# A change to a kernel

A Trainium2 kernel in raw Bass for eight cores. Each change is traced through the code before it is run; then its result is given, and at the end why.

## The inputs

From the reference program:

~~~python
D_MODEL = 1024
BATCH = 1
SEQ = 1024
DEPTH = 1
DEC_BATCH = 8
DEC_SEQ = 1
PAST_LEN = 2048
PAGE_SIZE = 128
SSM_EXPAND = 2
D_INNER = SSM_EXPAND * D_MODEL
SSM_HEAD_DIM = 64
SSM_HEADS = D_INNER // SSM_HEAD_DIM
SSM_GROUPS = 4
SSM_HPG = SSM_HEADS // SSM_GROUPS
D_STATE = 128
CONV_W = 4
CONV_DIM = D_INNER + 2 * SSM_GROUPS * D_STATE
SSD_CHUNK = 128
SB_HEAD_DIM = 64
SB_HEADS = D_MODEL // SB_HEAD_DIM
SB_KV_HEADS = 4
SB_REP = SB_HEADS // SB_KV_HEADS
SB_Q_BLOCK = 128
SB_SCALE = SB_HEAD_DIM ** -0.5
SB_BIAS_INIT = -7.0
D_FF = 4 * D_MODEL
DEEPNORM_ALPHA = (2.0 * DEPTH) ** 0.25
DEEPNORM_BETA = (8.0 * DEPTH) ** -0.25
LN_EPS = 1e-5
RMS_EPS = 1e-5
IN_SIZES = (D_INNER, CONV_DIM, SSM_HEADS, SB_HEADS * SB_HEAD_DIM,
            SB_KV_HEADS * SB_HEAD_DIM, SB_KV_HEADS * SB_HEAD_DIM, 2 * D_MODEL)
IN_DIM = sum(IN_SIZES)
IN_SPLITS = tuple(int(s) for s in np.cumsum(IN_SIZES)[:-1])
kernel_name = "hybrid_ssd_stickbreak_deepnorm_step"
~~~

The reference program's inputs, by name, type and shape, before any split over the cores:

~~~text
x_prompt: float32 [1, 1024, 1024]
x_sample: float32 [8, 1, 1024]
cache_k: float32 [1, 160, 128, 4, 64]
cache_v: float32 [1, 160, 128, 4, 64]
state_ssm: float32 [1, 8, 32, 64, 128]
state_conv: float32 [1, 8, 3, 3072]
page_table: int32 [8, 16]
w_in: float32 [1, 1024, 8736]
conv_w: float32 [1, 4, 3072]
conv_b: float32 [1, 3072]
dt_bias: float32 [1, 32]
a_log: float32 [1, 32]
d_skip: float32 [1, 32]
ssm_norm_w: float32 [1, 2048]
w_ssm_br: float32 [1, 2048, 1024]
w_attn_br: float32 [1, 1024, 1024]
sb_logit_bias: float32 [1, 16]
w_out: float32 [1, 1024, 1024]
ln1_g: float32 [1, 1024]
ln1_b: float32 [1, 1024]
w_up: float32 [1, 1024, 4096]
w_down: float32 [1, 4096, 1024]
ln2_g: float32 [1, 1024]
ln2_b: float32 [1, 1024]
~~~

## The kernel

This version passes the check below. Parts that the changes do not touch are left out, as marked.

~~~python
from contextlib import ExitStack
import numpy as np
import concourse.bass as bass
from concourse import mybir
F32 = mybir.dt.float32
F32R = mybir.dt.float32r
I32 = mybir.dt.int32
ACT = mybir.ActivationFunctionType
ALU = mybir.AluOpType
AX_X = mybir.AxisListType.X
NCORES = 8
D = 1024
SEQ = 1024
NDEC = 8
KT = D // 128
OWN = SEQ // NCORES
OWN0 = SEQ - OWN
NT = SEQ + 2
W = OWN + 1
NCH = SEQ // 128
HALF = NCH // 2
D_INNER = 2048
XT = D_INNER // 128
HEADS = 32
GROUPS = 4
CONV_DIM = D_INNER + 2 * GROUPS * 128
CT = CONV_DIM // 128
SB_HEADS = 16
HD = 64
PAST = 2048
COL_DT = D_INNER + CONV_DIM
PAGES = 16
N_POOL = 160
D_FF = 4096
UPT = D_FF // 128
SCALE = HD ** -0.5
ALPHA = 2.0 ** 0.25
EPS = 1e-5
FAR = 1e30
NPIECE = NT // 3
PIECES = [(n * NPIECE, (n + 1) * NPIECE) for n in range(3)]
RAWLEN = 3 + SEQ + 4
ACCLEN = RAWLEN - 3
CW = 4 + W
RAWC = 3 + OWN + 4
ACCC = RAWC - 3
NTAIL = 7
U_DT = 0
U_B = U_DT + 1
U_Q = U_B + GROUPS
U_K = U_Q + KT
U_V = U_K + 2
U_C = U_V + 2
U_SLOT = U_C + GROUPS
U_GATE = U_SLOT + 2 * XT
U_ATT = U_GATE + 2 * KT
U_SSM = U_ATT + KT
U_OUT = U_SSM + 2 * KT
U_UP = U_OUT + KT
U_DOWN = U_UP + UPT
N_UNIT = U_DOWN + 4 * KT
SPLIT = ([U_B + n for n in range(GROUPS)] + [U_K, U_K + 1, U_V, U_V + 1]
         + [U_SLOT + 2 * t + 1 for t in range(XT)])
PACED = [U_B + 2, U_B + 3, U_K + 1, U_V, U_V + 1]
KEY_PACE = [(U_B + 2, 0), (U_B + 2, 1), (U_B + 2, 2), (U_B + 3, 0), (U_B + 3, 1), (U_B + 3, 2), (U_Q, 2)]
VALUE_PACE = [(U_K + 1, 0), (U_K + 1, 1), (U_K + 1, 2), (U_V, 0), (U_V, 1), (U_V, 2), (U_V + 1, 0)]
LOADS = ([n for n in range(U_Q)] + [U_K] + [n for n in range(U_Q, U_K)] + [n for n in range(U_K + 1, N_UNIT)])
RING = 5
SETS = 2
BLOCK = 256
BLOCKS = SEQ // BLOCK
WARM, BRIDGE = 28, 4
FIRST_W = 2
MORE = (2 * KT * NT - (UPT + 2 * KT) * W) // (KT * 128)
O_GATE, O_ATT, O_SSM, O_OUT, O_UP = 0, 2 * KT, 3 * KT, 4 * KT, 5 * KT
O_DOWN = O_UP + UPT
OBANKS = 5
FIRST = 4
FOLD = 3
ADDED = 12
CENTRE = ((0, 2), (2, 4), (4, 5))
BY_VECTOR = (2, 5)
BY_SCALAR = tuple(n for n in range(KT) if n not in BY_VECTOR)
C_ID, C_TRI, C_KEEP, C_FAR, C_ONE, C_LIVE, C_ROW = 0, 128, 256, 384, 512, 640, 650
C_SEL, C_SELJ, C_LATER, C_FOLD, C_END = 651, 779, 795, 923, 939
def build(nc):
    def din(name, shape, dt=F32):
        return nc.dram_tensor(name, shape, dt, kind="ExternalInput").ap()
    def dout(name, shape):
        return nc.dram_tensor(name, shape, F32, kind="ExternalOutput").ap()
    x_in = din("x", [128, KT, NT])
    xo_in = din("xown_in", [128, KT, CW])
    w_in = din("w", [N_UNIT - 1, 128, KT * 128])
    wdt_in = din("wdt", [128, KT, HEADS])
    cst_in = din("cst", [128, C_END])
    convp_in = din("convp", [128, CT, 8])
    headp_in = din("headp", [128, 2])
    colp_in = din("colp", [128, 3 * 16 + 4 * KT])
    sbd_in = din("sbd", [128, 1])
    pages_in = din("pages", [128, PAGES], I32)
    cache_k = din("cache_k", [N_POOL * 128, 256])
    cache_v = din("cache_v", [N_POOL * 128, 256])
    h0_in = din("h0", [128, XT, 128])
    y_out = dout("y", [128, KT, W])
    kv_out = dout("kv", [128, 4, W])
    hl_out = dout("hl", [XT, 128, 128])
    tail_out = dout("tail", [128, CT, NTAIL])
    hd_out = dout("hd", [128, XT, 128])
    cum_scr = nc.dram_tensor("cum_scr", [HEADS, OWN], F32, kind="Internal").ap()
    with ExitStack() as ctx:
        def sb(name, shape, dt=F32):
            return ctx.enter_context(nc.sbuf_tensor(name, shape, dt))
        def sem(name):
            return ctx.enter_context(nc.semaphore(name))
        def next_at():
            return -(-nc.sbuf_base // 32) * 32
        x_at = next_at()
        xh = sb("xh", [128, KT, NT], F32R)
        xl = sb("xl", [128, KT, NT], F32R)
        late = nc.alloc_sbuf_tensor_at("late", [128, 2 * KT * NT], F32, offset=x_at)
        xo = sb("xo", [128, KT, CW])
        ring = sb("ring", [128, RING, KT, 128])
        wh = sb("wh", [128, SETS, KT, 128], F32R)
        wl = sb("wl", [128, SETS, KT, 128], F32R)
        cst = sb("cst_sb", [128, C_END])
        convp = sb("convp_sb", [128, CT, 8])
        headp = sb("headp_sb", [128, 2])
        colp = sb("colp_sb", [128, 3 * 16 + 4 * KT])
        sbd = sb("sbd_sb", [128, 1])
        ptab = sb("ptab", [128, PAGES], I32)
        pidx = sb("pidx", [128, PAGES], I32)
        kT_at = next_at()
        kT_v = sb("kT_v", [128, 2 * NT])
        vtok_at = next_at()
        vtok = sb("vtok", [128, NCH, 256])
        spare = nc.alloc_sbuf_tensor_at("spare", [128, 2, KT, 128], F32R, offset=vtok_at)
        bown = sb("bown", [128, GROUPS, W])
        cown = sb("cown", [128, GROUPS, ACCC])
        btok = sb("btok", [128, NCH, GROUPS * 128])
        qT = sb("qT", [128, KT, W])
        aT = qT
        hT_v = sb("hT_v", [128, XT * W])
        big_at = next_at()
        big = sb("big", [128, 4608])
        qsplit = nc.alloc_sbuf_tensor_at("qsplit", [128, 2, OWN], F32R, offset=kT_at)
        ksplit = nc.alloc_sbuf_tensor_at("ksplit", [128, 2, SEQ], F32R, offset=big_at + 4 * 2560)
        raw = sb("raw", [128, RAWLEN + 1])
        xs = sb("xs", [128, ACCLEN])
        xown = sb("xown", [128, 2, W])
        work = sb("work", [128, 4 * 1024 + 256])
        hst = sb("hst", [128, 2, 128])
# ... lines 152 to 161 left out
        PS = ctx.enter_context(nc.psum_tensor("PS", [128, 8, 512], F32))
        def cut(base, off, *shape):
            n = int(np.prod(shape))
            v = base[:, off:off + n]
            if len(shape) == 2:
                v = v.rearrange("p (a b) -> p a b", a=shape[0])
            elif len(shape) == 3:
                v = v.rearrange("p (a b c) -> p a b c", a=shape[0], b=shape[1])
            return v
# ... lines 171 to 175 left out
        lnp = colp[:, 48:48 + 4 * KT].rearrange("p (a n) -> p a n", a=4)
        kT = cut(kT_v, 0, 2, NT)
        hT = cut(hT_v, 0, XT, W)
        vT = cut(hT_v, 0, 2, NT)
        xin_a, xin_b = cut(work, 0, 4, NT), cut(big, 0, 4, NT)
        xin = [xin_a[:, k, :] for k in range(4)] + [xin_b[:, k, :] for k in range(4)]
        kst = cut(vtok[:, :, :].rearrange("p c n -> p (c n)"), 0, 4, 512)
        page = cut(big, 0, PAGES, 256)
        cbm = cut(big, 0, GROUPS, 128)
        M = cut(big, 512, 2, 2, 128)
        CE = cut(big, 1024, 2, 2, 128)
# ... lines 187 to 190 left out
        after = small[:, 49:50]
# ... lines 192 to 211 left out
        more = [cut(late, (UPT + 2 * KT) * W + KT * 128 * n, KT, 128) for n in range(MORE)]
        s_x = [sem(f"s_x{k}") for k in range(KT)]
        s_w = [sem(f"s_w{n}") for n in range(RING + MORE)]
        s_first, s_scaled, s_folded = sem("s_first"), sem("s_scaled"), sem("s_folded")
        s_cst, s_convp, s_par = sem("s_cst"), sem("s_convp"), sem("s_par")
        s_own, s_xo = sem("s_own"), sem("s_xo")
        s_xh, s_xl, s_wh, s_wl = sem("s_xh"), sem("s_xl"), sem("s_wh"), sem("s_wl")
        s_ptab, s_pidx = sem("s_ptab"), sem("s_pidx")
        s_kpg, s_vpg, s_pace = sem("s_kpg"), sem("s_vpg"), sem("s_pace")
# ... lines 221 to 248 left out
        s_rms, s_rmsq, s_gs = sem("s_rms"), sem("s_rmsq"), sem("s_gs")
        s_hid, s_yr = sem("s_hid"), sem("s_yr")
        s_mean, s_ctr, s_sqs, s_var, s_std, s_rstd, s_nd, s_ln_even, s_ln_odd, s_acc = (
            sem("s_mean"), sem("s_ctr"), sem("s_sqs"), sem("s_var"), sem("s_std"), sem("s_rstd"), sem("s_nd"),
            sem("s_ln_even"), sem("s_ln_odd"), sem("s_acc"))
        block = ctx.enter_context(nc.Block())
        place, loads, before = {}, {}, {}
        for i, u in enumerate(LOADS):
            n = (u - U_GATE) % len(s_w)
            further = u >= U_GATE and n >= RING
            at = n if further else (U_GATE + n if u >= U_GATE else i) % RING
            earlier = [v for v in LOADS[:i] if place[v] == at]
            place[u] = at
            loads[u] = len(earlier) + 1
            before[u] = earlier[-1] if earlier else U_GATE - 1 if further else None
        def tile_at(u):
            return ring[:, place[u]] if place[u] < RING else more[place[u] - RING]
        def split_at(u):
            i = SPLIT.index(u)
            return (spare[:, 0], spare[:, 1]) if u == U_B + 2 else (wh[:, i % SETS], wl[:, i % SETS])
        def split_done(u):
            return SPLIT.index(u) + 2
        def set_user(u):
            i = SPLIT.index(u)
            if u == U_B + 2 or i < SETS:
                return None
            return U_B if u == U_K else SPLIT[i - SETS]
        def loaded(u):
            return s_w[place[u]], 16 * loads[u]
        def evacuated(o):
            if o < O_ATT:
                return s_gev, o + 1
            if o < O_UP:
                return s_bev, o - O_ATT + 1
            if o < O_DOWN:
                return s_uev, o - O_UP + 1
            return s_dev, o - O_DOWN + 1
        def normed(l, n):
            if n in BY_VECTOR:
                return s_ln_odd, len(BY_VECTOR) * l + BY_VECTOR.index(n) + 1
            return s_ln_even, len(BY_SCALAR) * l + BY_SCALAR.index(n) + 1
        @block.sync
        def _(sp):
            def load(u):
                old = before[u]
                if old in SPLIT and place[u] < RING:
                    sp.wait_ge(s_wl, split_done(old))
                elif old is not None:
                    sp.wait_ge(s_unit, old + 1)
                sp.dma_start(tile_at(u).rearrange("p k n -> p (k n)"), w_in[u - 1]).then_inc(s_w[place[u]], 16)
            def load_cum(t):
                if t >= 2:
                    sp.wait_ge(s_y, t - 1)
                else:
                    sp.wait_ge(s_odc, 4)
                    sp.wait_ge(s_cumw, 16)
                sp.dma_start(CE[:, t % 2].rearrange("p h l -> p (h l)"),
                              cum_scr[2 * t:2 * t + 2].rearrange("h l -> (h l)").rearrange("(o n) -> o n", o=1)
                              .to_broadcast([128, 2 * OWN])).then_inc(s_cumr[t % 2], 16)
            for k in range(KT):
                sp.dma_start(xin[k], x_in[:, k, :]).then_inc(s_x[k], 16)
            sp.dma_start(headp[:, :], headp_in).then_inc(s_par, 16)
            sp.dma_start(colp[:, :], colp_in).then_inc(s_par, 16)
            sp.dma_start(sbd[:, :], sbd_in).then_inc(s_par, 16)
            sp.dma_start(convp[:, :, :], convp_in).then_inc(s_convp, 16)
            load(U_B + 2)
            sp.dma_start(cst[:, :], cst_in).then_inc(s_cst, 16)
            load(U_B + 3)
            sp.dma_start(xo[:, :, :], xo_in).then_inc(s_xo, 16)
            for u in LOADS[RING:]:
                load(u)
                t, odd = divmod(u - U_SLOT - RING - 1, 2)
                if not odd and 0 <= t < XT:
                    load_cum(t)
                if u == U_SLOT + 2:
                    sp.wait_ge(s_kv, 4)
                    sp.dma_start(kv_out[:, 0:2, :], kT[:, :, OWN0:OWN0 + W]).then_inc(s_out, 16)
                    sp.dma_start(kv_out[:, 2:4, :], vT[:, :, OWN0:OWN0 + W]).then_inc(s_out, 16)
            sp.wait_ge(s_tail, CT)
            sp.dma_start(tail_out, tail[:, :, :]).then_inc(s_out, 16)
            for lo in range(0, KT, 2):
                hi = lo + 2
                sp.wait_ge(*normed(1, hi - 2))
                sp.wait_ge(*normed(1, hi - 1))
                sp.dma_start(y_out[:, lo:hi, :], res[:, lo:hi, :]).then_inc(s_out, 16)
            sp.wait_ge(s_out, 16 * 7)
            for n in range(4):
                sp.wait_ge(s_hdo[n], 16 * (XT // 4))
            sp.wait_ge(s_hlo, 16 * XT)
        @block.tensor
        def _(pe):
            mm, tr = nc.tensor.matmul, nc.tensor.transpose
            def passes(out, u, k, hi, lo, start, stop):
                w_hi, w_lo = (w[:, k, :] for w in split_at(u))
                mm(out, w_hi, hi, start=start, stop=False)
                mm(out, w_hi, lo, start=False, stop=False)
                return mm(out, w_lo, hi, start=False, stop=stop)
            def all_tokens(u, b0, between=()):
                paced = u in PACED
                pe.wait_ge(s_wl, split_done(u))
                order = [(k, n) for n in range(3) for k in range(KT)]
                for i, (k, n) in enumerate(order):
                    lo, hi = PIECES[n]
                    op = passes(PS[:, b0 + n, 0:NPIECE], u, k, xh[:, k, lo:hi], xl[:, k, lo:hi], k == 0,
                                k == KT - 1)
                    if i == len(order) - 1:
                        op.then_inc(s_unit, 1)
                    elif paced and k == KT - 1:
                        op.then_inc(s_pace, 1)
                    for f in between:
                        f(i)
            def weights(u):
                pe.wait_ge(*loaded(u))
                return tile_at(u)
            def own_tokens(u, out, before=0):
                w = weights(u)
                for k in range(KT):
                    op = mm(out, w[:, k, :], xo[:, k, 4 - before:CW], start=(k == 0), stop=(k == KT - 1))
                op.then_inc(s_unit, 1)
            def turn_tokens(src, b0):
                for c in range(NCH):
                    op = tr(PS[:, b0 + c // 4, 128 * (c % 4):128 * (c % 4) + 128], src[:, 128 * c:128 * c + 128], ident)
                return op
            def step_of_unit(u, b0, k):
                for n, (lo, hi) in enumerate(PIECES):
                    op = passes(PS[:, b0 + n, 0:NPIECE], u, k, xh[:, k, lo:hi], xl[:, k, lo:hi], k == 0,
                                k == KT - 1)
                if k == KT - 1:
                    op.then_inc(s_unit, 1)
            def step_of_dt(k):
                for b in range(BLOCKS):
                    rows = 32 * (BLOCKS - 1 - b)
                    op = mm(PS[rows:rows + HEADS, 6, 0:BLOCK + 2], wdt[:, k, :], xin[k][:, BLOCK * b:BLOCK * b + BLOCK + 2],
                            start=(k == 0), stop=(k == KT - 1))
                if k == KT - 1:
                    op.then_inc(s_unit, 1)
            pe.wait_ge(s_init, 1)
            def zeros(count):
                for _ in range(count):
                    mm(PS[:, 7, 0:128], sqacc[:, 0:128], sqacc[:, 0:128], start=True, stop=True)
            zeros(WARM)
            pe.wait_ge(s_w[0], 16)
            for k in range(KT + 3):
                if k < KT:
                    pe.wait_ge(s_x[k], 16)
                    step_of_dt(k)
                    if k == 0:
                        zeros(BRIDGE)
                for n in range(2):
                    lag = 1 + 2 * n
                    if n == 0 and k == lag:
                        pe.wait_ge(s_wl, 1)
                    if k == lag + (FIRST_W if n == 0 else 0):
                        pe.wait_ge(s_wl, split_done(U_B + n))
                    if 0 <= k - lag < KT:
                        pe.wait_ge(s_xl, k - lag + 1)
                        step_of_unit(U_B + n, 3 - 3 * n, k - lag)
            def turn_b(j):
                if j == 0:
                    pe.wait_ge(s_cst, 16)
                pe.wait_ge(s_silu, j + 1)
                if j:
                    pe.wait_ge(s_btok, j)
                turn_tokens(xs, 6).then_inc(s_btr, 1)
            def between_b2(i):
                if i == 11:
                    pe.wait_ge(s_dt, 1)
                    turn_b(0)
            def between_b3(i):
                if i == 6:
                    turn_b(1)
# ... lines 420 to 437 left out
            def turn_dt():
                pe.wait_ge(s_dt, 16)
                pe.wait_ge(s_btok, 4)
                for j in range(2):
                    tr(PS[:, 6, 128 * j:128 * j + 128], dte[:, 128 * j:128 * j + 128], ident)
                tr(PS[:, 6, 256:288], dtr[0:HEADS, 128:256], ident[0:HEADS, 0:HEADS])
                tr(PS[:, 6, 288:320], dtu[0:HEADS, 128:256], ident[0:HEADS, 0:HEADS])
                for n in range(2):
                    op = mm(PS[:, 6, 320 + 16 * n:336 + 16 * n], sel, dtl[0:HEADS, 16 * n:16 * n + 16], start=True, stop=True)
                op.then_inc(s_dtT, 1)
            def key_scores(c):
                pe.wait_ge(s_kst, 4 * c + 4)
                for jb in range(4):
                    op = mm(PS[96 - 32 * jb:128 - 32 * jb, 3, :], qbd[:, c, :], kst[:, jb, :], start=(c == 0), stop=(c == 1))
                op.then_inc(s_zmm, 1)
# ... lines 453 to 470 left out
            def between_keys(i):
                if i == 1:
                    turn_dt()
                elif i % 2 == 1 and 3 <= i < 21:
                    key_step(i // 2 - 1)
# ... lines 476 to 506 left out
            Y, PV, SIN, SOWN = (PS[:, 7, 128 * n:128 * n + 128] for n in range(4))
# ... lines 508 to 519 left out
            def turn_weights(t):
                pe.wait_ge(s_we, t + 1)
                turn_tokens(zb, 5).then_inc(s_wtr, 1)
# ... lines 523 to 551 left out
            def turn_x(t):
                pe.wait_ge(s_silu, GROUPS + t + 1)
                pe.wait_ge(s_wtc, t + 1)
                turn_tokens(xs, 5).then_inc(s_xtr, 1)
            def state(t):
                g = t // (XT // GROUPS)
                pe.wait_ge(s_xw, 2 * t + 2)
                pe.wait_ge(s_pvc, t + 1)
                if t:
                    pe.wait_ge(s_y1, t)
                for c in range(NCH):
                    op = mm(SIN if c < NCH - 1 else SOWN, btok[:, c, 128 * g:128 * g + 128], xw[:, 128 * c:128 * c + 128],
                            start=(c in (0, NCH - 1)), stop=(c >= NCH - 2))
                op.then_inc(s_st, 1)
            def slot_zero_b0():
                turn_tokens(vT[:, 1, :], 3).then_inc(s_vtr, 1)
# ... lines 568 to 578 left out
            for t in range(XT):
# ... lines 580 to 609 left out
                if t:
                    state(t - 1)
            def out_units(o, us, src, ready=None):
                if o >= OBANKS:
                    pe.wait_ge(*evacuated(o - OBANKS))
                for n, u in enumerate(us):
                    w = weights(u)
                    for k in range(KT):
                        i = KT * n + k
                        if ready is not None:
                            pe.wait_ge(*ready(i))
                        op = mm(PS[:, o % OBANKS, 0:W], w[:, k, :], src[:, i, :], start=(i == 0),
                                stop=(i == KT * len(us) - 1))
                    op.then_inc(s_unit, 1)
# ... lines 624 to 673 left out
                sums(0, O_OUT, n)
            def unit_of_scaled(n):
                pe.wait_ge(*evacuated(O_UP + n - OBANKS))
                w = weights(U_UP + n)
                for k in range(KT):
                    if n == 0:
                        pe.wait_ge(s_scaled, k + 2)
                    op = mm(PS[:, (O_UP + n) % OBANKS, 0:W + 2], w[:, k, :], scaled[:, k, :], start=(k == 0), stop=(k == KT - 1))
                op.then_inc(s_unit, 1)
            for n in range(FOLD):
                unit_of_scaled(n)
            for n in range(FOLD, UPT):
                out_units(O_UP + n, [U_UP + n], res, (lambda i: normed(0, i)) if n == FOLD else None)
            for n in range(KT):
                out_units(O_DOWN + n, [U_DOWN + 4 * n + p for p in range(4)], hid,
                          (lambda i: (s_hid, i + 1)) if n == 0 else None)
                sums(1, O_DOWN, n)
        @block.scalar
        def _(act):
            def fn(out, in_, f, **kw):
                return nc.scalar.activation(out, in_, f, **kw)
            def split_w(u):
                i = SPLIT.index(u)
                act.wait_ge(*loaded(u))
                if set_user(u) is not None:
                    act.wait_ge(s_unit, set_user(u) + 1)
                nc.scalar.copy(split_at(u)[0], tile_at(u)).then_inc(s_wh, 1)
            def split_x(k):
                act.wait_ge(s_x[k], 16)
                nc.scalar.copy(xh[:, k, :], xin[k]).then_inc(s_xh, 1)
            def keep_raw(i, ct, b0):
                if i:
                    act.wait_ge(s_conv, 4 * i)
                    act.wait_ge(s_tail, i if i <= GROUPS else i + GROUPS)
                nc.scalar.copy(raw[:, 3:3 + 2 * NPIECE].rearrange("p (a b) -> p a b", a=2), PS[:, b0:b0 + 2, 0:NPIECE])
                nc.scalar.copy(raw[:, 3 + 2 * NPIECE:3 + SEQ], PS[:, b0 + 2, 0:SEQ - 2 * NPIECE])
                nc.scalar.copy(raw[:, 3 + SEQ:6 + SEQ], convp[:, ct, 5:8])
                nc.scalar.copy(raw[:, RAWLEN - 1:RAWLEN], PS[:, b0 + 2, SEQ - 2 * NPIECE:SEQ + 1 - 2 * NPIECE]).then_inc(s_raw, 1)
            def first_tap(i, ct):
                act.wait_ge(s_raw, i + 1)
                if 0 < i <= GROUPS:
                    act.wait_ge(s_btr, i)
                elif i:
                    act.wait_ge(s_xtr, i - GROUPS)
                else:
                    act.wait_ge(s_init, 3)
                fn(xs[:, :], raw[:, 0:ACCLEN], ACT.Identity, bias=convp[:, ct, 4:5], scale=convp[:, ct, 0:1]).then_inc(s_conv, 1)
            def conv_silu(i, own):
                act.wait_ge(s_conv, 4 * i + 4)
                fn(own[:, 0:OWN], xs[:, OWN0:SEQ], ACT.Silu)
                fn(own[:, OWN:OWN + 1], xs[:, ACCLEN - 1:ACCLEN], ACT.Silu).then_inc(s_own, 1)
                act.wait_ge(s_own, i + 1)
                fn(xs[:, :], xs[:, :], ACT.Silu).then_inc(s_silu, 1)
            def keep_all(n, dst, b0):
                act.wait_ge(s_unit, U_K + n + 1)
                nc.scalar.copy(dst.rearrange("p (a b) -> p a b", a=3), PS[:, b0:b0 + 3, 0:NPIECE]).then_inc(s_kv, 1)
            def load(u):
                act.dma_start(tile_at(u).rearrange("p k n -> p (k n)"), w_in[u - 1]).then_inc(s_w[place[u]], 16)
            first = tile_at(U_B).rearrange("p k n -> p (k n)")
            cut_at = FIRST_W * 128
            act.dma_start(wdt, wdt_in).then_inc(s_w[0], 16)
            act.dma_start(first[:, 0:cut_at], w_in[U_B - 1, :, 0:cut_at]).then_inc(s_first, 16)
            act.dma_start(first[:, cut_at:], w_in[U_B - 1, :, cut_at:]).then_inc(s_w[place[U_B]], 16)
            load(U_B + 1)
            def split_first():
                act.wait_ge(s_first, 16)
                nc.scalar.copy(split_at(U_B)[0][:, 0:FIRST_W], tile_at(U_B)[:, 0:FIRST_W]).then_inc(s_wh, 1)
            def split_rest():
                act.wait_ge(*loaded(U_B))
                nc.scalar.copy(split_at(U_B)[0][:, FIRST_W:], tile_at(U_B)[:, FIRST_W:]).then_inc(s_wh, 1)
            split_first()
            for k in range(KT):
                split_x(k)
                if k == 1:
                    split_rest()
                if k == 2:
                    split_w(U_B + 1)
            act.wait_ge(s_par, 48)
            fn(headp[:, 1:2], headp[:, 1:2], ACT.Exp).then_inc(s_dta, 1)
            split_w(U_B + 2)
            act.wait_ge(s_convp, 16)
            act.wait_ge(s_unit, U_B + 1)
            keep_raw(0, 16, 3)
            first_tap(0, 16)
            act.wait_ge(s_dt, 1)
            fn(dte, dtr, ACT.Abs).then_inc(s_dta, 1)
            act.wait_ge(s_dta, 2)
            fn(dte, dte, ACT.Exp, scale=-1.0).then_inc(s_dta, 1)
            split_w(U_B + 3)
            conv_silu(0, bown[:, 0, :])
            keep_raw(1, 17, 0)
            first_tap(1, 17)
            act.preload_act_table_set("natural_log_exp_and_others")
            act.wait_ge(s_dt, 2)
            fn(dtl, dtu, ACT.Ln).then_inc(s_dta, 1)
            act.wait_ge(s_dta, 4)
            act.wait_ge(s_dt, 3)
            fn(dtu, dtl, ACT.Exp, scale=-1.0).then_inc(s_dta, 1)
            conv_silu(1, bown[:, 1, :])
            act.wait_ge(s_unit, U_B + 3)
            keep_raw(2, 18, 3)
            first_tap(2, 18)
            split_w(U_K)
            conv_silu(2, bown[:, 2, :])
            act.wait_ge(s_unit, U_B + 4)
            keep_raw(3, 19, 0)
            first_tap(3, 19)
            def decay_to_own():
                act.wait_ge(s_dt, 13)
                fn(dte[:, 0:BLOCK], dtv[:, 1:BLOCK + 1], ACT.Exp, bias=after).then_inc(s_dta, 1)
                act.wait_ge(s_dta, 6)
                fn(dte[0:HEADS, 128:256], dtu[0:HEADS, 128:256], ACT.Exp, bias=dtu[0:HEADS, 255:256], scale=-1.0).then_inc(s_dta, 1)
                fn(dtl[0:HEADS, BLOCK:BLOCK + 1], dtl[0:HEADS, BLOCK:BLOCK + 1], ACT.Exp).then_inc(s_dta, 1)
            def keep_q(n):
                act.wait_ge(s_unit, U_Q + n + 1)
                nc.scalar.copy(qT[:, n, :], PS[:, 3 + n % 3, 0:W]).then_inc(s_qev, 1)
            for n in range(4):
                if n == 3:
                    decay_to_own()
                keep_q(n)
            conv_silu(3, bown[:, 3, :])
            for n in range(4, KT):
                keep_q(n)
                if n == KT - 2:
                    split_w(U_K + 1)
            act.wait_ge(s_dtT, 2)
            act.wait_ge(s_cumw, 16)
            act.wait_ge(s_zmm, 2)
            fn(zd, PS[:, 3, :], ACT.Identity, bias=sbd[:, :], scale=SCALE).then_inc(s_zev, 1)
            fn(ld, PS[:, 3, :], ACT.Abs, bias=sbd[:, :], scale=SCALE).then_inc(s_zev, 1)
            act.preload_act_table_set("natural_log_exp_and_others")
# ... lines 805 to 827 left out
            def attention_exp(t):
                act.wait_ge(s_sub, t + 1)
                fn(zb, zb, ACT.Exp).then_inc(s_we, 1)
# ... lines 831 to 850 left out
            def keep_weights(t):
                act.wait_ge(s_wtr, t + 1)
                if t:
                    act.wait_ge(s_pv, t)
                nc.scalar.copy(wts, PS[:, 5:7, :].rearrange("p a b -> p (a b)")).then_inc(s_wtc, 1)
            def split_keys(c):
                if c == 0:
                    act.wait_ge(s_od, 1)
                    act.wait_ge(s_kv, 1)
                else:
                    act.wait_ge(s_sc, XT // 2)
                nc.scalar.copy(ksplit[:, 0, :], kT[:, c, 0:SEQ]).then_inc(s_kh, 1)
            def split_queries(n):
                if n == 0:
                    act.wait_ge(s_kl, 1)
                    act.wait_ge(s_out, 32)
                    act.wait_ge(s_qev, 1)
                else:
                    act.wait_ge(s_sc, 2 * n)
                nc.scalar.copy(qsplit[:, 0, :], qT[:, n, 0:OWN]).then_inc(s_qh, 1)
            def store_state(t):
                act.wait_ge(s_pd, 4 * t + 4)
                act.dma_start(hd_out[:, t, :], h0[:, t % 4, :]).then_inc(s_hdo[t % 4], 16)
            def load_state(t):
                if t >= 4:
                    act.wait_ge(s_hdo[t % 4], 16 * (t // 4))
                act.dma_start(h0[:, t % 4, :], h0_in[:, t, :]).then_inc(s_h0in[t % 4], 16)
            def decay_exp(t):
                act.wait_ge(s_seg, 2 * t + 2)
                fn(M[:, t % 2], M[:, t % 2], ACT.Exp)
                fn(CE[:, t % 2], CE[:, t % 2], ACT.Exp).then_inc(s_ceexp, 1)
            def slot_silu(t):
                if t >= 2:
                    act.wait_ge(s_y1, t - 1)
                    act.wait_ge(s_yd, t - 1)
                conv_silu(GROUPS + t, xown[:, t % 2, :])
# ... lines 887 to 911 left out
                    slot_silu(t - 1)
                act.wait_ge(s_zg, t + 1)
                fn(hT[:, t, :], hT[:, t, :], ACT.Silu).then_inc(s_zs, 1)
                act.preload_act_table_set("natural_log_exp_and_others")
                attention_softplus(t)
                if t % 2 and t + 1 < XT:
                    split_queries((t + 1) // 2)
                if t == XT // 2 - 1:
                    split_keys(1)
            last = XT - 1
            store_state(last - 1)
            act.wait_ge(s_unit, U_GATE)
            keep_raw(GROUPS + last, last, 0)
            first_tap(GROUPS + last, last)
            attention_exp(last)
            decay_exp(last)
            def gate(n):
                act.wait_ge(s_unit, U_GATE + n + 1)
                fn(gT[:, n, :], PS[:, (O_GATE + n) % OBANKS, 0:W], ACT.Sigmoid).then_inc(s_gev, 1)
            gate(0)
            gate(1)
            gate(2)
            keep_weights(last)
            slot_silu(last)
            for n in range(3, 2 * KT):
                gate(n)
            store_state(last)
            act.wait_ge(s_rms, 1)
            fn(nrm[:, 0, :], PS[:, 6, 0:W], ACT.Sqrt, bias=small[:, 0:1], scale=1.0 / D_INNER).then_inc(s_rmsq, 1)
            def norm_tail(l, o):
                for c, (lo, hi) in enumerate(CENTRE):
                    act.wait_ge(s_ctr, 7 * l + c + 1)
                    fn(sqs[:, lo:hi, :], res[:, lo:hi, :], ACT.Square).then_inc(s_sqs, 1)
                if l == 0:
                    nc.scalar.copy(scaled[:, :, W:W + 2], lnp[:, 0:2, :].rearrange("p a n -> p n a")).then_inc(s_scaled, 1)
                for n, before in ((KT - 3, (0, 1, 2, 3)), (KT - 2, (4, 5, 6)), (KT - 1, (7,))):
                    act.wait_ge(*evacuated(o + n))
                    fn(sqs[:, n, :], res[:, n, :], ACT.Square).then_inc(s_sqs, 1)
                    if l == 0:
                        for m in before:
                            fn(scaled[:, m, 0:W], res[:, m, :], ACT.Copy, scale=lnp[:, 0, m:m + 1]).then_inc(s_scaled, 1)
                act.wait_ge(s_rstd, 5 * l + 4)
                fn(nrm[:, 2, :], nrm[:, 2, :], ACT.Sqrt, bias=small[:, 0:1]).then_inc(s_std, 1)
                for n in BY_SCALAR:
                    act.wait_ge(s_nd, KT * l + n + 1)
                    g, b = lnp[:, 2 * l, n:n + 1], lnp[:, 2 * l + 1, n:n + 1]
                    fn(res[:, n, :], res[:, n, :], ACT.Identity, bias=b, scale=g).then_inc(s_ln_even, 1)
            norm_tail(0, O_OUT)
            for n in range(FOLD):
                act.wait_ge(s_folded, 3 * n + 3)
                fn(hid[:, n, :], hid[:, n, :], ACT.Relu, bias=fold_cols[:, 2 * n + 1:2 * n + 2], scale=-1.0).then_inc(s_uev, 1)
            for n in range(FOLD, UPT):
                act.wait_ge(s_unit, U_UP + n + 1)
                fn(hid[:, n, :], PS[:, (O_UP + n) % OBANKS, 0:W], ACT.Relu).then_inc(s_uev, 1)
            norm_tail(1, O_DOWN)
        @block.vector
        def _(dve):
            v = nc.vector
            tt, ts, stt, copy = v.tensor_tensor, v.tensor_scalar, v.scalar_tensor_tensor, v.tensor_copy
            def split_w(u):
                dve.wait_ge(s_wh, split_done(u))
                hi, lo = split_at(u)
                tt(lo, tile_at(u), hi.bitcast(F32), ALU.subtract).then_inc(s_wl, 1)
            def split_x(k):
                dve.wait_ge(s_xh, k + 1)
                tt(xl[:, k, :], xin[k], xh[:, k, :].bitcast(F32), ALU.subtract).then_inc(s_xl, 1)
            v.memset(sqacc[:, :], 0.0).then_inc(s_init, 1)
            v.memset(small[:, 0:1], EPS).then_inc(s_init, 1)
            v.memset(raw[:, 0:3], 0.0).then_inc(s_init, 1)
            v.memset(qbd[:, :, :], 0.0).then_inc(s_init, 1)
            def conv(i, ct):
                dve.wait_ge(s_raw, i + 1)
                if i < GROUPS:
                    copy(tail[:, ct, :], raw[:, SEQ:SEQ + NTAIL]).then_inc(s_tail, 1)
                for k in range(1, 4):
                    dve.wait_ge(s_conv, 4 * i + k)
                    stt(xs[:, :], raw[:, k:k + ACCLEN], convp[:, ct, k:k + 1], xs[:, :], ALU.mult, ALU.add).then_inc(s_conv, 1)
            def keep_b(j):
                dve.wait_ge(s_btr, j + 1)
                copy(btok[:, :, 128 * j:128 * j + 128],
                     PS[:, 6:8, :].rearrange("p a (c n) -> p (a c) n", n=128)).then_inc(s_btok, 1)
            def split_part(count, lo, hi):
                dve.wait_ge(s_wh, count)
                w_hi, w_lo = split_at(U_B)
                tt(w_lo[:, lo:hi], tile_at(U_B)[:, lo:hi], w_hi[:, lo:hi].bitcast(F32), ALU.subtract).then_inc(s_wl, 1)
            split_part(1, 0, FIRST_W)
            for k in range(KT):
                split_x(k)
                if k == 1:
                    split_part(2, FIRST_W, KT)
                if k == 2:
                    split_w(U_B + 1)
            dve.wait_ge(s_init, 4)
            dve.wait_ge(s_par, 48)
            dve.wait_ge(s_dta, 1)
            dve.wait_ge(s_unit, U_DT + 1)
            ts(dtr, PS[:, 6, 0:BLOCK + 2], headp[:, 0:1], None, ALU.add).then_inc(s_dt, 1)
            split_w(U_B + 2)
            dve.wait_ge(s_convp, 16)
            conv(0, 16)
            e, u, l, w = dte, dtu, dtl, dtv
            split_w(U_B + 3)
            dve.wait_ge(s_dta, 3)
            ts(u, e, 1.0, None, ALU.add).then_inc(s_dt, 1)
            dve.wait_ge(s_dt, 2)
            ts(w, u, 1.0, None, ALU.subtract).then_inc(s_dt, 1)
            dve.wait_ge(s_dt, 3)
            tt(w, e, w, ALU.subtract).then_inc(s_dt, 1)
            keep_b(0)
            conv(1, 17)
            dve.wait_ge(s_dta, 5)
            tt(w, w, u, ALU.mult).then_inc(s_dt, 1)
            dve.wait_ge(s_dt, 5)
            tt(l, l, w, ALU.add).then_inc(s_dt, 1)
            dve.wait_ge(s_dt, 6)
            stt(dtr, dtr, 0.0, l, ALU.max, ALU.add).then_inc(s_dt, 1)
            dve.wait_ge(s_dt, 7)
            ts(l, dtr, headp[:, 1:2], -1.0, ALU.mult, ALU.mult).then_inc(s_dt, 1)
            dve.wait_ge(s_dt, 8)
            dve.wait_ge(s_cst, 16)
            one = cst[:, C_ONE:C_ONE + 1]
            v.tensor_tensor_scan(dtu[0:HEADS, 128:256], one[0:HEADS, :].to_broadcast([HEADS, OWN]), dtl[0:HEADS, 128:256], 0.0,
                                 ALU.mult, ALU.add).then_inc(s_dt, 1)
            dve.wait_ge(s_dt, 9)
            v.memset(dtl[0:HEADS, 128:256], 0.0).then_inc(s_dt, 1)
            v.memset(dtv[:, BLOCK:BLOCK + 1], 0.0).then_inc(s_dt, 1)
            dve.wait_ge(s_dt, 11)
            v.tensor_tensor_scan(dtv[:, BLOCK - 1::-1], one.to_broadcast([128, BLOCK]), dtl[:, BLOCK - 1::-1], 0.0,
                                 ALU.mult, ALU.add).then_inc(s_dt, 1)
            keep_b(1)
            conv(2, 18)
            split_w(U_K)
            keep_b(2)
            conv(3, 19)
            dve.wait_ge(s_dtT, 1)
            copy(after, PS[:, 6, 0:1]).then_inc(s_dt, 1)
            dve.wait_ge(s_dta, 8)
            tt(dte[:, 0:BLOCK], dte[:, 0:BLOCK], dtr[:, 0:BLOCK], ALU.mult).then_inc(s_dt, 1)
            ts(dtl[0:HEADS, 0:16], selj, dtr[0:HEADS, BLOCK:BLOCK + 1], None, ALU.mult).then_inc(s_dt, 1)
            ts(dtl[0:HEADS, 16:32], selj, dtl[0:HEADS, BLOCK:BLOCK + 1], None, ALU.mult).then_inc(s_dt, 1)
            keep_b(3)
            split_w(U_K + 1)
            dve.wait_ge(s_dtT, 2)
            for j in range(2):
                tt(tokw[:, j:NCH:2, :], PS[:, 6, 128 * j:128 * j + 128].rearrange("p (c h) -> p c h", h=HEADS)[:, ::-1, :],
                   live[:, j:NCH:2].rearrange("p (c o) -> p c o", o=1).to_broadcast([128, BLOCKS, HEADS]), ALU.mult)
            tt(tokw[:, NCH:NCH + 2, :], PS[:, 6, 256:320].rearrange("p (c h) -> p c h", h=HEADS),
               live[:, NCH:NCH + 2].rearrange("p (c o) -> p c o", o=1).to_broadcast([128, 2, HEADS]), ALU.mult).then_inc(s_tokw, 1)
            copy(dec[:, :, :].rearrange("p a b -> p (a b)"), PS[:, 6, 320:352]).then_inc(s_dec, 1)
            dve.wait_ge(s_qev, KT)
# ... lines 1062 to 1099 left out
            def split_keys(c):
                dve.wait_ge(s_kh, c + 1)
                tt(ksplit[:, 1, :], kT[:, c, 0:SEQ], ksplit[:, 0, :].bitcast(F32), ALU.subtract).then_inc(s_kl, 1)
            def split_queries(n):
                dve.wait_ge(s_qh, n + 1)
                tt(qsplit[:, 1, :], qT[:, n, 0:OWN], qsplit[:, 0, :].bitcast(F32), ALU.subtract).then_inc(s_ql, 1)
# ... lines 1106 to 1117 left out
            def out_y(t):
                dve.wait_ge(s_y, t + 1)
                if t >= 2:
                    dve.wait_ge(s_h, 4 * (t - 2) + 1)
                stt(y1[:, t % 2, 0:OWN], xown[:, t % 2, 0:OWN], dskip[:, t:t + 1], PS[:, 7, 0:128], ALU.mult,
                    ALU.add).then_inc(s_y1, 1)
            def keep_output(t):
                n = t // 2
                dve.wait_ge(s_pv, t + 1)
                if t:
                    dve.wait_ge(s_y, t)
                if t % 2:
                    dve.wait_ge(s_pvc, t)
                    tt(aT[:, n, 0:OWN], aT[:, n, 0:OWN], PS[:, 7, 128:256], ALU.add).then_inc(s_pvc, 1)
                else:
                    copy(aT[:, n, 0:OWN], PS[:, 7, 128:256]).then_inc(s_pvc, 1)
# ... lines 1134 to 1168 left out
            def decays(t):
                dve.wait_ge(s_cumr[t % 2], 16 * (t // 2 + 1))
                if t >= 2:
                    dve.wait_ge(s_y, t - 1)
                for h in range(2):
                    ts(M[:, t % 2, h, :], CE[:, t % 2, h, :], tokw[:, 9, 2 * t + h:2 * t + h + 1], 0.0, ALU.subtract,
                       ALU.min).then_inc(s_seg, 1)
            def decays_cb(t):
                dve.wait_ge(s_ceexp, t + 1)
                dve.wait_ge(s_cbm, 1)
                g = t // (XT // GROUPS)
                tt(M[:, t % 2], M[:, t % 2], cbm[:, g:g + 1, :].to_broadcast([128, 2, 128]), ALU.mult).then_inc(s_M, 1)
# ... lines 1181 to 1193 left out
            def decode_y(t):
                yd = small[:, 32 + t:33 + t]
                dve.wait_ge(s_ydm, t + 1)
                v.tensor_reduce(yd, t2[:, 0:128], AX_X, ALU.add).then_inc(s_yr, 1)
                dve.wait_ge(s_yr, t + 1)
                if t >= 2:
                    dve.wait_ge(s_h, 4 * (t - 2) + 1)
                stt(y1[:, t % 2, OWN:OWN + 1], xown[:, t % 2, OWN:OWN + 1], dskip[:, t:t + 1], yd, ALU.mult,
                    ALU.add).then_inc(s_yd, 1)
# ... lines 1203 to 1234 left out
            def bank(o, n_units):
                dve.wait_ge(s_unit, n_units)
                return PS[:, o % OBANKS, 0:W]
# ... lines 1238 to 1250 left out
            def residual(l, x, out, done):
# ... lines 1252 to 1256 left out
                dve.wait_ge(*evacuated((O_DOWN if l else O_OUT) + FIRST))
                for lo, hi in CENTRE:
                    tt(res[:, lo:hi, :], res[:, lo:hi, :], nrm[:, 0:1, :].to_broadcast([128, hi - lo, W]),
                       ALU.subtract).then_inc(s_ctr, 1)
                for n in range(FIRST + 1, KT):
# ... lines 1262 to 1280 left out
                def scale_shift(n):
                    dve.wait_ge(s_nd, KT * l + n + 1)
                    ts(res[:, n, :], res[:, n, :], lnp[:, 2 * l, n:n + 1], lnp[:, 2 * l + 1, n:n + 1], ALU.mult,
                       ALU.add).then_inc(s_ln_odd, 1)
# ... lines 1285 to 1292 left out
            def finish_scaled(n):
                dve.wait_ge(s_unit, U_UP + n + 1)
                col = fold_cols[:, 2 * n:2 * n + 2]
                at = PS[:, (O_UP + n) % OBANKS, :]
                copy(col, at[:, W:W + 2]).then_inc(s_folded, 1)
                dve.wait_ge(s_folded, 3 * n + 1)
                stt(hid[:, n, :], nrm[:, 0, :], col[:, 0:1], at[:, 0:W], ALU.mult, ALU.subtract).then_inc(s_folded, 1)
                dve.wait_ge(s_folded, 3 * n + 2)
                tt(hid[:, n, :], hid[:, n, :], nrm[:, 3, :], ALU.mult).then_inc(s_folded, 1)
# ... lines 1302 to 1306 left out
        def _(pool):
# ... lines 1308 to 1314 left out
            def piece_done(u, piece):
                if piece < 2:
                    pool.wait_ge(s_pace, 2 * PACED.index(u) + piece + 1)
                else:
                    pool.wait_ge(s_unit, u + 1)
            def load_pages(cache, s, pace):
                for n in range(PAGES):
                    if n and n % 2 == 0:
                        piece_done(*pace[n // 2 - 1])
                    pool.indirect_dma_start(out=page[:, n, :], out_offset=None, in_=cache,
                                            in_offset=bass.IndirectOffsetOnAxis(ap=pidx[:, n:n + 1], axis=0)).then_inc(s, 16)
# ... lines 1326 to 1329 left out
            def keep_tail(i, ct):
                pool.wait_ge(s_raw, i + 1)
                copy(tail[:, ct, :], raw[:, SEQ:SEQ + NTAIL]).then_inc(s_tail, 1)
# ... lines 1333 to 1347 left out
            def decay_c(t):
                g = t // (XT // GROUPS)
                pool.wait_ge(s_ceexp, t + 1)
                copy(cend[:, 2 * t:2 * t + 2], CE[:, t % 2, :, OWN - 1]).then_inc(s_cend, 1)
                pool.wait_ge(s_cend, t + 1)
                tt(CE[:, t % 2], CE[:, t % 2], cown[:, g:g + 1, 0:OWN].to_broadcast([128, 2, 128]), ALU.mult).then_inc(s_CE, 1)
# ... lines 1354 to 1372 left out
            def gate(t):
                pool.wait_ge(s_y1, t + 1)
                pool.wait_ge(s_yd, min(t + 2, XT))
                pool.wait_ge(s_zs, t + 1)
                tt(hT[:, t, :], hT[:, t, :], y1[:, t % 2, :], ALU.mult).then_inc(s_h, 1)
                pool.wait_ge(s_h, 4 * t + 1)
                tt(t2[:, :], hT[:, t, :], hT[:, t, :], ALU.mult).then_inc(s_h, 1)
                pool.wait_ge(s_h, 4 * t + 2)
                tt(sqacc[:, :], sqacc[:, :], t2[:, :], ALU.add).then_inc(s_h, 1)
                ts(hT[:, t, :], hT[:, t, :], nrmw[:, t:t + 1], None, ALU.mult).then_inc(s_h, 1)
# ... lines 1383 to 1397 left out
            def add_up(l, o):
                for n in range(1, FIRST):
                    pool.wait_ge(*evacuated(o + n))
                    if n > 1:
                        pool.wait_ge(s_acc, ADDED * l + n - 1)
                    elif l:
                        pool.wait_ge(s_mean, 2 * l)
                    tt(racc, res[:, 0, :] if n == 1 else racc, res[:, n, :], ALU.add).then_inc(s_acc, 1)
# ... lines 1406 to 1415 left out
            def centre(l):
                pool.wait_ge(s_rstd, 5 * l + 2)
                for lo in (2, 4, 6):
                    if l == 0:
                        pool.wait_ge(s_scaled, lo + 3)
                    if lo == 6:
                        pool.wait_ge(s_sqs, 6 * l + 6)
                    tt(res[:, lo:lo + 2, :], res[:, lo:lo + 2, :], nrm[:, 0:1, :].to_broadcast([128, 2, W]),
                       ALU.subtract).then_inc(s_acc, 1)
            add_up(0, O_OUT)
# ... lines 1426 to 1433 left out
def _tile(w):
    return w.reshape(KT, 128, 128).transpose(1, 0, 2).reshape(128, KT * 128)
def _columns(v):
    return v.reshape(-1, 128).T
def _weight_tiles(w_in, w_ssm, w_att, w_out, w_up, w_down):
    col_z, col_x = 0, D_INNER
    col_b = col_x + D_INNER
# ... lines 1441 to 1447 left out
    cols = lambda w, at: _tile(w[:, at:at + 128])
    out = [cols(w_in, col_b + 128 * n) for n in range(GROUPS)]
    out += [_tile(w_in[:, col_q:col_q + D][:, h]) for h in heads]
    out += [cols(w_in, col_k + 128 * n) for n in range(2)]
    out += [cols(w_in, col_v + 128 * n) for n in range(2)]
    out += [cols(w_in, col_c + 128 * n) for n in range(GROUPS)]
    for t in range(XT):
        out += [cols(w_in, at + 128 * t) for at in (col_z, col_x)]
    out += [cols(w_in, col_g + 128 * n) for n in range(2 * KT)]
    w_att = w_att[np.concatenate(heads)]
    out += [cols(w_att, 128 * n) for n in range(KT)]
    out += [cols(w_ssm[1024 * h:1024 * h + 1024], 128 * n) for n in range(KT) for h in range(2)]
    out += [cols(w_out, 128 * n) for n in range(KT)]
    out += [cols(w_up, 128 * n) for n in range(UPT)]
    out += [cols(w_down[1024 * h:1024 * h + 1024], 128 * n) for n in range(KT) for h in range(4)]
    return np.stack(out)
def _constants(c):
    a = np.zeros((128, C_END), np.float32)
    p, j = np.arange(128)[:, None], np.arange(128)[None, :]
    a[:, C_ID:C_ID + 128] = p == j
    a[:, C_TRI:C_TRI + 128] = j >= p
    a[:, C_KEEP:C_KEEP + 128] = j < p
    a[:, C_FAR:C_FAR + 128] = np.where(j < p, 0.0, FAR)
    a[:, C_ONE:C_ONE + 128] = 1.0
    a[:, C_LIVE + NCH - 1 - c:C_LIVE + 10] = 1.0
    a[:, C_ROW] = np.arange(128)
    h = np.arange(HEADS)[:, None]
    a[:HEADS, C_SEL:C_SEL + 128] = h % 2 == j // 64
    a[:HEADS, C_SELJ:C_SELJ + 16] = h // 2 == np.arange(16)[None, :]
    a[:, C_LATER:C_LATER + 128] = (p % 32 == j % 32) & (p // 32 < j // 32)
    a[:, C_FOLD:C_FOLD + SB_HEADS] = p % 32 == np.arange(SB_HEADS)[None, :]
    return a
def kernel(x_prompt, x_sample, cache_k, cache_v, state_ssm, state_conv, page_table,
           w_in, conv_w, conv_b, dt_bias, a_log, d_skip, ssm_norm_w, w_ssm_br, w_attn_br,
           sb_logit_bias, w_out, ln1_g, ln1_b, w_up, w_down, ln2_g, ln2_b):
    import concourse.bacc as bacc
    from concourse.bass_utils import run_bass_kernel_spmd
    f = lambda a: np.asarray(a)
    w_in0 = f(w_in)[0]
    shared = {
        "wdt": w_in0[:, COL_DT:COL_DT + HEADS].reshape(KT, 128, HEADS).transpose(1, 0, 2),
        "w": _weight_tiles(w_in0, f(w_ssm_br)[0], f(w_attn_br)[0], f(w_out)[0], f(w_up)[0], f(w_down)[0]),
        "headp": np.tile(np.stack([f(dt_bias)[0], f(a_log)[0]], axis=1), (4, 1)),
        "colp": np.concatenate([np.repeat(f(d_skip)[0].reshape(16, 2), 64, axis=1).T,
                                np.broadcast_to(f(sb_logit_bias), (128, SB_HEADS)),
                                _columns(f(ssm_norm_w)[0])]
                               + [_columns(f(a)[0]) for a in (ln1_g, ln1_b, ln2_g, ln2_b)], axis=1),
        "sbd": np.tile(np.concatenate([f(sb_logit_bias)[0], np.zeros(16, np.float32)]), 4)[:, None],
        "cache_k": f(cache_k)[0].reshape(N_POOL * 128, 256),
        "cache_v": f(cache_v)[0].reshape(N_POOL * 128, 256),
    }
    shared = {n: np.ascontiguousarray(a) for n, a in shared.items()}
    conv = np.concatenate([f(conv_w)[0], f(conv_b)], axis=0)
    in_maps = []
    for c in range(NCORES):
        n = OWN * (c + 1)
        x = np.zeros((NT, D), np.float32)
        x[SEQ - n:SEQ] = f(x_prompt)[0, :n]
        x[SEQ] = f(x_sample)[c, 0]
        own = {
            "x": x.T.reshape(KT, 128, NT).transpose(1, 0, 2),
            "xown_in": x[OWN0 - 4:OWN0 + W].T.reshape(KT, 128, CW).transpose(1, 0, 2),
            "cst": _constants(c),
            "convp": np.concatenate([conv, f(state_conv)[0, c]], axis=0).reshape(8, CT, 128).transpose(2, 1, 0),
            "pages": np.broadcast_to(f(page_table)[c], (128, PAGES)),
            "h0": f(state_ssm)[0, c].reshape(XT, 128, 128).transpose(1, 0, 2),
        }
        in_maps.append({**shared, **{k: np.ascontiguousarray(a) for k, a in own.items()}})
    nc = bacc.Bacc("TRN2", target_bir_lowering=False, num_devices=1)
    build(nc)
    r = run_bass_kernel_spmd(nc, in_maps, core_ids=list(range(NCORES))).results
    rows = lambda a: a.transpose(2, 1, 0).reshape(a.shape[2], -1)
    y = [rows(r[c]["y"]) for c in range(NCORES)]
    k = [rows(r[c]["kv"][:, 0:2]) for c in range(NCORES)]
    v = [rows(r[c]["kv"][:, 2:4]) for c in range(NCORES)]
    tail = [rows(r[c]["tail"]) for c in range(NCORES)]
    prompt = lambda a: np.concatenate([b[:OWN] for b in a])
    sample = lambda a: np.stack([b[OWN:OWN + 1] for b in a])
    kv = (4, HD)
    return (
        prompt(y)[None],
        sample(y),
        prompt(k).reshape(1, 1, SEQ, *kv),
        prompt(v).reshape(1, 1, SEQ, *kv),
        np.ascontiguousarray(r[-1]["hl"].transpose(0, 2, 1)).reshape(1, 1, HEADS, 64, 128),
        tail[-1][None, None, 0:3],
        sample(k).reshape(1, NDEC, 1, *kv),
        sample(v).reshape(1, NDEC, 1, *kv),
        np.stack([r[c]["hd"].transpose(1, 0, 2).reshape(HEADS, 64, 128) for c in range(NCORES)])[None],
        np.stack([t[4:7] for t in tail])[None],
    )
~~~

## The check

Each version is built for the chip and then run in the instruction-level simulator with its race detector on. The run must end, and the outputs must be finite and agree with the reference within bounds. A version can fail by a data race, a semaphore race, a deadlock, NaN or inf, wrong values, a read of memory that it has not written, or a refusal by the build. The simulator fills memory that was never written with NaN and refuses most reads of bytes that still belong to an earlier tile.

## Change 1, to the kernel above

~~~diff
--- before.py
+++ after.py
@@ -88,7 +88,7 @@
         return nc.dram_tensor(name, shape, dt, kind="ExternalInput").ap()
     def dout(name, shape):
         return nc.dram_tensor(name, shape, F32, kind="ExternalOutput").ap()
-    x_in = din("x", [128, KT, NT])
+    x_in = din("x", [KT, 128, NT])
     xo_in = din("xown_in", [128, KT, CW])
     w_in = din("w", [N_UNIT - 1, 128, KT * 128])
     wdt_in = din("wdt", [128, KT, HEADS])
@@ -306,7 +306,7 @@
                               cum_scr[2 * t:2 * t + 2].rearrange("h l -> (h l)").rearrange("(o n) -> o n", o=1)
                               .to_broadcast([128, 2 * OWN])).then_inc(s_cumr[t % 2], 16)
             for k in range(KT):
-                sp.dma_start(xin[k], x_in[:, k, :]).then_inc(s_x[k], 16)
+                sp.dma_start(xin[k], x_in[k]).then_inc(s_x[k], 16)
             sp.dma_start(headp[:, :], headp_in).then_inc(s_par, 16)
             sp.dma_start(colp[:, :], colp_in).then_inc(s_par, 16)
             sp.dma_start(sbd[:, :], sbd_in).then_inc(s_par, 16)
@@ -731,17 +731,13 @@
                 act.dma_start(tile_at(u).rearrange("p k n -> p (k n)"), w_in[u - 1]).then_inc(s_w[place[u]], 16)
             first = tile_at(U_B).rearrange("p k n -> p (k n)")
             cut_at = FIRST_W * 128
+            act.dma_start(first[:, 0:cut_at], w_in[U_B - 1, :, 0:cut_at]).then_inc(s_first, 16)
             act.dma_start(wdt, wdt_in).then_inc(s_w[0], 16)
-            act.dma_start(first[:, 0:cut_at], w_in[U_B - 1, :, 0:cut_at]).then_inc(s_first, 16)
             act.dma_start(first[:, cut_at:], w_in[U_B - 1, :, cut_at:]).then_inc(s_w[place[U_B]], 16)
             load(U_B + 1)
-            def split_first():
-                act.wait_ge(s_first, 16)
-                nc.scalar.copy(split_at(U_B)[0][:, 0:FIRST_W], tile_at(U_B)[:, 0:FIRST_W]).then_inc(s_wh, 1)
             def split_rest():
                 act.wait_ge(*loaded(U_B))
                 nc.scalar.copy(split_at(U_B)[0][:, FIRST_W:], tile_at(U_B)[:, FIRST_W:]).then_inc(s_wh, 1)
-            split_first()
             for k in range(KT):
                 split_x(k)
                 if k == 1:
@@ -994,6 +990,8 @@
                 dve.wait_ge(s_wh, count)
                 w_hi, w_lo = split_at(U_B)
                 tt(w_lo[:, lo:hi], tile_at(U_B)[:, lo:hi], w_hi[:, lo:hi].bitcast(F32), ALU.subtract).then_inc(s_wl, 1)
+            dve.wait_ge(s_first, 16)
+            copy(split_at(U_B)[0][:, 0:FIRST_W], tile_at(U_B)[:, 0:FIRST_W]).then_inc(s_wh, 1)
             split_part(1, 0, FIRST_W)
             for k in range(KT):
                 split_x(k)
@@ -1505,7 +1503,7 @@
         x[SEQ - n:SEQ] = f(x_prompt)[0, :n]
         x[SEQ] = f(x_sample)[c, 0]
         own = {
-            "x": x.T.reshape(KT, 128, NT).transpose(1, 0, 2),
+            "x": x.T.reshape(KT, 128, NT),
             "xown_in": x[OWN0 - 4:OWN0 + W].T.reshape(KT, 128, CW).transpose(1, 0, 2),
             "cst": _constants(c),
             "convp": np.concatenate([conv, f(state_conv)[0, c]], axis=0).reshape(8, CT, 128).transpose(2, 1, 0),
~~~

### Trace

1. Hunks in order.
   - `x_in` becomes `[KT, 128, NT]`.
   - The SP loads read `x_in[k]` into `xin[k]`, incrementing `s_x[k]`.
   - On the ACT queue, the `s_first` DMA moves ahead of the `wdt` DMA. `split_first` is deleted, which removes ACT's wait on `s_first`, the copy into `wh[:, 0, 0:2]` and its `s_wh` increment.
   - On VectorE, a wait on `s_first`, the same copy and an `s_wh` increment are added ahead of `split_part(1, 0, FIRST_W)`.
   - The host array loses its transpose.

2. Does the new layout carry the same numbers? `x.T` is [1024, 1026] and reshapes to (8, 128, 1026). Entry `[k, p, n]` is feature 128k+p of token n. The old array had this at `[p, k, n]`, and `x_in[:, k, :]` read it. `x_in[k]` is [128, 1026], and `xin[k]` is [128, NT]. For k = 0, 3 and 7 the values are identical, and `s_x[k]` still reaches 16.

3. Does the DMA swap disturb counts? `wdt` increments `s_w[0]`, and PE waits for `s_w[0]` at 16. `first[:, 0:256]` increments `s_first`, while the remainder increments `s_w[place[U_B]]`. `LOADS` starts 0, 1, 2, 3, 4, so U_B=1 has place 1 and `loads` 1. The three destinations do not overlap by these lines, although the definition of `wdt` is left out. Each semaphore keeps its own total, so the order of issue is immaterial.

4. Is the new VectorE copy legal and fed? It reads F32 `ring[:, 1, 0:2]` after `dve.wait_ge(s_first, 16)`, the full count of its DMA. It writes F32R `wh[:, 0, 0:2]`, SBUF to SBUF; VectorE already writes F32R tiles in `split_w` and `split_x`. The source was written under that name by the ACT-issued DMA.

5. Which increments can reach `s_wh`? Before the change ACT alone supplied them in program order: `split_first` 1, `split_rest` 2, `split_w(U_B + 1)` 3, then later splits. Now the VectorE copy supplies one, and ACT supplies one from `split_rest`, one from `split_w(U_B + 1)`, and so on. Totals agree: `split_done(U_B + 1)` is 1+2 = 3.

6. Can the first wait be met by the wrong increment? `split_part(1, 0, 2)` executes `dve.wait_ge(s_wh, 1)` and then reads `w_hi[:, 0:2]`, the copy's output. ACT reaches `split_rest` after `split_x(0)` and `split_x(1)`. These wait for `s_x[0]` and `s_x[1]`, and `split_rest` waits for `loaded(U_B)`, which is `s_w[1]` at 16. None of these comes from VectorE or from `s_first`. So `split_rest` may raise `s_wh` to 1 before the copy has done so.

7. Could the DMA order close this? The `s_first` piece is issued ahead of the `s_w[1]` piece on ACT's queue, but the Trainium skill's DMA page says completion is not FIFO per issuing engine. Even with `s_first` complete, VectorE may still be executing the copy when ACT increments. Nothing between the engines orders the two.

8. Could VectorE's own order close it? The copy precedes the subtract on the same queue, but the VectorE page says that the drain does not make a same-engine read after write safe without a semaphore. The semaphore here is the wait of step 6, and a value of 1 no longer identifies the copy. If ACT meets it, the subtract may read `wh` before the copy has landed. This is a count shared by two unordered producers, one being the copy whose completion the wait is meant to prove.

9. Do the later waits also mix producers? `split_part(2, 2, 8)` waits for 2. By then either the copy plus `split_rest`, or `split_rest` plus `split_w(U_B + 1)`, can supply that count; both contain `split_rest`, so the data it reads is present. At 3, `split_w(U_B + 1)` has the copy and two ACT increments as the first three, and ACT's next split, U_B+2, comes only after the loop, after waiting on `s_par`. If the copy were late, that fourth one could also count, but it still follows the earlier ACT splits.

10. Do PE's waits change? `s_wl` is incremented only by VectorE in the printed lines: 1 for the first part, 2 for the rest, 3 for U_B+1. PE waits for 1, then 2, then 3, as before. Reuse of ring place 1 waits for `s_wl` at 2, after both VectorE reads of that tile. The removed ACT wait leaves no ACT reader of the first two slices.

11. Weighing: layout, DMA counts and operands hold. The fault is at `dve.wait_ge(s_wh, 1)`, which either ACT's `split_rest` or VectorE's copy can meet. Likely timing would favour the copy, with values then correct, but the race detector judges ordering, not luck. The forecast is a semaphore race on `s_wh`; the data race on `wh[:, 0, 0:2]` is its consequence.

Verdict before the run: it fails with a semaphore race (chance of passing: 10 in 100).

### Result

The version failed with a semaphore race.

~~~text
SemaphoreRace: Activation (I-4883) increments semaphore 132:s_wh from 1 to 2 and is not ordered after DVE (I-6019)'s wait for it >= 1, which can be met by DVE (I-6017) (incremented it to 1) and also by this update: on hardware the wait may pass after either.
~~~

## Trying a fix

Step 6 found this: Activation I-4883 fits `split_rest`, DVE I-6017 the moved copy, and I-6019 the subtract waiting for 132:`s_wh` >= 1. The repair can order ACT's increment after the copy's; one ACT wait does that and leaves every later count unchanged.

~~~diff
--- before.py
+++ after.py
@@ -738,4 +738,5 @@
             def split_rest():
                 act.wait_ge(*loaded(U_B))
+                act.wait_ge(s_wh, 1)
                 nc.scalar.copy(split_at(U_B)[0][:, FIRST_W:], tile_at(U_B)[:, FIRST_W:]).then_inc(s_wh, 1)
             for k in range(KT):
~~~

ACT increments `s_wh` only after seeing 1, which only the VectorE copy can then supply, so 2 and 3 come after the increment the first wait counted. The copy needs `s_first` alone, so no cycle forms, and the totals stay 1, 2, 3. The remaining risks are a fault hidden behind this one and VectorE's F32R copy rounding differently from ACT's; both look small. Chance of passing: 90 in 100.

The patched version passed the check.

The pass confirms that ACT's wait orders its increment after the copy's, and that neither risk in the forecast showed in the check; the patched version was not run on a chip. The patch cures the fault and keeps every hunk of the change, none of which was tested alone. It gives up an overlap: `split_rest`, and the ACT work behind it, can no longer run ahead of VectorE's copy.

## Why change 1 failed

The rule comes from how a wait for at least a count behaves: an increment that it did not count is safe when it is ordered after the wait, or after the increments that the wait counted. It races when it is ordered after neither and the wait can also be met by it in place of a counted one. Before the change, ACT's program order protected these lines: every `s_wh` increment in the printed lines came from ACT, so a value of 1 meant that `split_first` was done.

The result of the failing version on a chip could be wrong: the Trainium skill's VectorE page says that the drain does not protect a same-engine read after write, so an early ACT increment could let the subtract read `wh` stale (not run).

The trace in hindsight. The trace's forecast was right. Steps 5 to 8 decided it: two producers on `s_wh`, no order between `split_rest` and VectorE's wait, and no safety from queue order. Recounted: `split_done(U_B + 1)` is 1 + 2 = 3, and the three `s_wl` values hold. Step 10's "both VectorE reads of that tile" is one short: VectorE's new copy also reads that tile, ahead of the two subtracts on the same queue, so the step's conclusion stands. Step 11's "Likely timing would favour the copy" was a guess; the run agrees, since the message has DVE's update taking the count to 1. The data race on `wh[:, 0, 0:2]` named there as a consequence is not in the message; in the patched version 1 can come only from the copy, so the subtract's wait proves that the copy is done. Step 3 left the definition of `wdt` open; the patched version's pass is consistent with no overlap there.

To carry over. When one of several increments of a counting semaphore moves to another engine, check each wait on that semaphore for whether another engine's unordered increment can meet its count.
